# A change to a kernel

A Trainium2 kernel in raw Bass. Each change is traced through the code before it is run; then its result is given, and at the end why.

## The inputs

From the reference program:

~~~python
D_MODEL = 1024
BATCH = 1
SEQ = 256
DEPTH = 1
ATT_Q_HEADS = 8
ATT_KV_HEADS = 2
ATT_HEAD_DIM = 64
WINDOW = 128
ATT_BLOCK = 128
GLA_HEADS = 4
GLA_DK = 64
GLA_DV = 128
GLA_GATE_RANK = 16
GLA_GATE_NORMALIZER = 16.0
GLA_CHUNK = 64
N_EXPERTS = 32
TOP_K = 4
D_EXPERT = 1024
SWIGLU_LIMIT = 7.0
SWIGLU_ALPHA = 1.702
MOE_BLOCK = 128
NORM_EPS = 1e-6
ATT_WIDTH = ATT_Q_HEADS * ATT_HEAD_DIM
ATT_KV_WIDTH = ATT_KV_HEADS * ATT_HEAD_DIM
GLA_K_WIDTH = GLA_HEADS * GLA_DK
GLA_V_WIDTH = GLA_HEADS * GLA_DV
MIX_WIDTH = ATT_WIDTH + GLA_V_WIDTH
IN_SPLITS = (ATT_WIDTH, ATT_KV_WIDTH, ATT_KV_WIDTH, GLA_K_WIDTH, GLA_K_WIDTH, GLA_V_WIDTH, GLA_V_WIDTH, GLA_GATE_RANK)
IN_WIDTH = 2 * ATT_WIDTH + 2 * ATT_KV_WIDTH + 2 * GLA_K_WIDTH + 2 * GLA_V_WIDTH + GLA_GATE_RANK - ATT_WIDTH
D_FF = 2816
A_HEADS = 8
A_HEAD_DIM = 64
A_WIDTH = A_HEADS * A_HEAD_DIM
MOBA_BLOCK = 256
MOBA_TOPK = 3
Q_CHUNK = 64
G_GROUPS = 8
G_CHUNK = 128
G_WIDTH = 512
G_GROUP_DIM = G_WIDTH // G_GROUPS
def setup_inputs(seed=0):
    out = dict(first_inputs(seed))
    for name, value in second_inputs(seed + 1).items():
        if name != "x":
            out[name + "_2"] = value
    return out
def setup_inputs(seed=0):
    import zlib
    import numpy as np
    out = dict(_drawn_inputs(seed))
    spreads = {}
    factors = {'g_post_mix': 4.626,
     'g_post_ffn': 8.0,
     'g_gla_norm': 2.715,
     'sinks': 4.359,
     'b_router': 3.606,
     'b_mlp1': 7.807,
     'b_mlp2': 8.0,
     'ffn1_norm_2': 2.792,
     'mix_norm_2': 2.812,
     'gmlp_ln_g_2': 8.0,
     'gmlp_ln_b_2': 45.82,
     'gmlp_b_s_2': 3.798,
     'b_gate_2': 8.0,
     'ffn2_norm_2': 3.149}
    for name, (base, spread) in spreads.items():
        noise = np.random.default_rng([zlib.crc32(name.encode()), seed]).standard_normal(out[name].shape)
        drawn = base * np.exp(spread * noise) if base else spread * noise
        out[name] = __import__('jax').numpy.asarray(drawn.astype(out[name].dtype))
    for name, factor in factors.items():
        out[name] = (out[name] * factor).astype(out[name].dtype)
    return out
~~~

## The kernel

This version passes the check below. Parts that the changes do not touch are left out, as marked.

~~~python
import itertools
from contextlib import ExitStack
import numpy as np
import concourse.bass as bass
from concourse import mybir
F32 = mybir.dt.float32
F32R = mybir.dt.float32r
BF16 = mybir.dt.bfloat16
I32 = mybir.dt.int32
U32 = mybir.dt.uint32
A = mybir.AluOpType
F = mybir.ActivationFunctionType
# ... lines 13 to 20 left out
NE = 32
SPARE = 20
LATE_ROWS = 12
# ... lines 24 to 35 left out
class Sig:
    def __init__(self, sem, names):
        self.sem, self.n = sem, 0
        self.count = {name: i + 1 for i, name in enumerate(names)}
        assert len(self.count) == len(names)
    def __call__(self, *name):
        return self.sem, self.count[name if len(name) > 1 else name[0]]
    def hit(self, *name):
        self.n += 1
        assert self.count[name if len(name) > 1 else name[0]] == self.n, (name, self.n)
        return self.sem, 1
class Ring:
    def __init__(self, sems):
        self.sems, self.uses, self.loads = sems, [0] * len(sems), {}
    def plan(self, slot, *key):
        self.uses[slot] += 1
        self.loads[key] = slot, slot, 16 * self.uses[slot]
    def plan_second(self, slot, first, *key):
        self.loads[key] = slot, *self.loads[first][1:]
    def slot(self, *key):
        return self.loads[key][0]
    def __call__(self, *key):
        _, by, value = self.loads[key]
        return self.sems[by], value
    def hit(self, *key):
        return self.sems[self.loads[key][1]], 16
# ... lines 62 to 65 left out
W2_ORDER = (0, 2, 1, 3)
W1_ORDER = (0, 2, 4, 6, 1, 3, 5, 7)
def moe_loads():
    out = []
    for e in range(NE):
        single = range(8) if e < 6 else (6, 7) if e == NE - 1 else ()
# ... lines 72 to 78 stand in the diff
BY_TOKEN = ((0, 0), (0, 1), (1, 0), (1, 1))
BY_COLUMN = ((0, 0), (1, 0), (0, 1), (1, 1))
def ffn_units(n):
    first = [("gate", 0), ("up", 0), ("gate", 1), ("up", 1)]
    first += [("down", 0), ("gate", 2)] if n == 1 else [("gate", 2), ("down", 0)]
# ... lines 84 to 105 left out
def build(nc, I, out):
    with ExitStack() as ctx:
        ctx.enter_context(nc.sbuf_tensor("fence", [128, NW], F32))
        def at(name, off, shape, dt=F32):
# ... lines 110 to 115 left out
            elif len(shape) == 3:
                ap = ap.rearrange("p (a b c) -> p a b c", a=shape[0], b=shape[1])
            return ap
        def sem(name):
            return ctx.enter_context(nc.semaphore(name))
        def sig(name, *names):
            return Sig(sem(name), list(names))
        def f32(ap):
            return ap.bitcast(F32)
        def two(ap):
            return ap.rearrange("p (x n) -> p x n", x=2)
        bank = [ctx.enter_context(nc.psum_tensor(f"bank{i}", [128, 512], F32)) for i in range(8)]
        P = RING * SLOT
        Q = P + 136
        SC = Q + 4032
        S13, S14, S15 = PLACE[13], PLACE[14], PLACE[15]
        ring = Ring([sem(f"ring{i}") for i in range(RING + 1)])
        pair_of = {s: at(f"w{s}", PLACE[s], [2 * SLOT]) for s in MOE_SLOTS[0::2]}
        slot = {s: pair_of[MOE_SLOTS[i // 2 * 2]][:, i % 2 * SLOT:i % 2 * SLOT + SLOT] for i, s in enumerate(MOE_SLOTS)}
        slot[SIDE] = at(f"w{SIDE}", SC + 13056, [SLOT])
        FIRST_SLOTS = (4, 5, 6, 7, 8, 9, 1, 2, 3)
        first_loads = [("ada", 0, kt) for kt in range(8)]
        first_loads += [("win", 2), ("win", 0), ("win", 1), ("ada", 1, 0), ("ada", 1, 1), ("win", 3), ("ada", 1, 2),
                        ("ada", 1, 3), ("win", 4), ("ada", 1, 4), ("ada", 1, 5), ("win", 5), ("ada", 1, 6),
                        ("ada", 1, 7), ("win", 6), ("ada", 2, 0), ("ada", 2, 1), ("ada", 2, 2), ("win", 7),
                        ("ada", 2, 3), ("ada", 2, 4), ("ada", 2, 5), ("win", 8), ("ada", 2, 6), ("ada", 2, 7)]
        first_loads += [("wout", j) for j in range(4)]
        for i, key in enumerate(first_loads):
            ring.plan(FIRST_SLOTS[i % 9], *key)
# ... lines 145 to 150 stand in the diff
        for i, (name, s, _, _) in enumerate(LOADS2):
            ring.plan(SLOTS2[i % 6], name, s)
        pk = at("pk", P, [PK_N])
        ident = at("ident", Q + 512, [128])
# ... lines 155 to 224 left out
        wl = {j: at(f"wl{j}", PLACE[ring.slot("win", j)], [8, 256], F32R) for j in SPLIT}
        win = {j: slot[ring.slot("win", j)].rearrange("p (a b) -> p a b", a=8) for j in range(9)}
        OUT_H = (10, 12, 0, 11)
        woh = [at(f"woh{j}", PLACE[i], [2, 1024], F32R) for j, i in enumerate(OUT_H)]
        wol = [at(f"wol{j}", PLACE[ring.slot("wout", j)], [2, 1024], F32R) for j in range(4)]
        wout = [two(slot[ring.slot("wout", j)]) for j in range(4)]
# ... lines 231 to 249 left out
        SGT = at("SGT", SC + 6656, [2, 256])
        glu, sg, lin = [at(n, SC + 7296 + 512 * i, [512]) for i, n in enumerate(("glu", "sg", "lin"))]
        aT = at("aT", SC + 8832, [4, 128])
        ysb0 = at("ysb0", SC + 15104, [2, 512])
        SGT0 = at("SGT0", P + 128, [2, 256])
        ysb = at("ysb", SC + 9344, [2, 512])
# ... lines 256 to 269 left out
        acc = [[bank[2], bank[3]], [bank[4], bank[5]]]
        UG, UL, Y, M = bank[0], bank[1], bank[6], bank[7]
# ... lines 272 to 317 left out
        d_pk, d_x, d_wup, d_b2, d_pk2, d_ws, d_ln, d_bs, d_fn = [
            sem(n) for n in ("d_pk", "d_x", "d_wup", "d_b2", "d_pk2", "d_ws", "d_ln", "d_bs", "d_fn")]
        d_b1 = [sem("d_b1_0"), sem("d_b1_1")]
        d_out = {tc: sem(f"d_out{tc[0]}{tc[1]}") for tc in BY_TOKEN}
# ... lines 322 to 339 left out
        sg_p = sig("sg_p", *range(NE // 2))
        scat_p = sig("scat_p", *range(1, LATE_ROWS // 2), 0, *range(LATE_ROWS // 2, NE // 2 - 1),
# ... lines 342 to 377 left out
        ys_v = sig("ys_v", *range(NE))
# ... lines 379 to 424 left out
        ys_s = sig("ys_s", *range(NE))
        SGT_s = sig("SGT_s", *range(NE // 2))
# ... lines 427 to 454 left out
        xstep, xturn = sem("xstep"), sem("xturn")
# ... lines 456 to 462 left out
        def half(x):
            return slice(64 * x, 64 * x + 64)
        pair = [(bank[0], bank[1]), (bank[2], bank[3])]
        def pe_first(pe):
            def ada(q, k0, k1):
# ... lines 468 to 470 left out
                for kt in range(k0, k1):
                    pe.wait_ge(*ring("ada", q, kt))
                    w = slot[ring.slot("ada", q, kt)]
                    for j in range(4):
                        mm = pe.matmul(bk[32 * j:32 * j + 32, :], cs[:, kt, :], w[:, 512 * j:512 * j + 512],
                                       start=(kt == 0), stop=(kt == 7), skip_group_check=True,
                                       tile_position=(0, 32 * j))
# ... lines 478 to 514 left out
            def qk(c):
# ... lines 516 to 525 left out
                for x, bk in enumerate(pair[c % 2]):
                    pe.matmul(bk[:, 0:128], qT[half(x), c, 0:128], kT[half(x), 0:128], start=False, stop=True,
                              skip_group_check=True)
                for x, bk in enumerate(pair[c % 2]):
                    mm = pe.matmul(bk[:, 128:384], qT[half(x), c, 128:256], kT[half(x), :], start=False, stop=True,
                                   skip_group_check=True)
# ... lines 532 to 570 left out
            pe.wait_ge(*ring("win", 2))
# ... lines 572 to 674 left out
            for h in range(4):
                for t in range(2):
# ... lines 677 to 679 left out
                    for n in (2 * t, 2 * t + 1):
                        if n:
                            mm = pe.matmul(o[:, 64 * (n % 2):64 * (n % 2) + 64], St[:, h // 2, n - 1, :],
                                           qe[:, h % 2, h // 2, 64 * n:64 * n + 64], start=False, stop=True,
                                           skip_group_check=True)
# ... lines 685 to 719 left out
            def clear(t):
                for d in range(2):
                    pe.matmul(bank[2 + 2 * t + d][:, :], zb[0:32, :],
                              identb[0:32].unsqueeze(1).to_broadcast([32, 4, 128]), start=True, stop=True,
                              skip_group_check=True)
            def route(t):
                if t == 0:
                    pe.wait_ge(*rterm_v("wrg"))
                for kt in range(8):
# ... lines 729 to 731 left out
                    mm = pe.matmul(bank[t][32 * j:32 * j + 32, 0:128], wrg[:, kt, :],
                                   x1T[:, kt, 128 * t:128 * t + 128], start=(kt < 4), stop=(kt >= 4),
                                   skip_group_check=True, tile_position=(0, 32 * j))
# ... lines 735 to 742 left out
            for a in range(2):
                for h in range(2):
                    mm = pe.matmul(bank[7][half(h), 16 * a:16 * a + 16], ident[:, a:128:2],
                                   gs2.rearrange("p v k -> p (v k)"), start=True, stop=True, skip_group_check=True,
                                   tile_position=(0, 64 * h))
# ... lines 748 to 808 left out
        def pe_moe(pe):
            x_registers(pe, "pe")
            def bias(e):
# ... lines 812 to 818 left out
                for Ub, o in ((UG, 0), (UL, 1)):
                    for j in range(2):
                        pe.matmul(Ub[half(j), :], sel[:, e:e + 1].to_broadcast([96, 64]),
                                  b1[:, 1024 * j + o:1024 * j + 1024:2], start=True, stop=False,
                                  skip_group_check=True, tile_position=(0, 64 * j))
            def gather_part(e, B, k0, k1):
# ... lines 825 to 827 left out
                for n, (kt, p, t) in enumerate(todo):
# ... lines 829 to 833 left out
                    mm = pe.matmul(B[:, 64 * (kt - k0):64 * (kt - k0) + 64], xb[:, p, t, 128 * kt:128 * kt + 128],
                                   Sb[e % 2][:, t, :], start=(n == 0), stop=(n == len(todo) - 1),
                                   skip_group_check=True)
                return mm
            def gather(e):
                if e == 0:
# ... lines 840 to 843 left out
                    gather_part(0, Y, 4, 8).then_inc(*gath_p.hit(0))
# ... lines 845 to 851 left out
            def gates(p):
                pe.wait_ge(*SG_g(2 * p + 1))
                pe.wait_ge(*ys_s(2 * p))
                pe.wait_ge(*ys_v(2 * p))
                for x in range(2):
                    for t in range(2):
# ... lines 858 to 863 stand in the diff
                for n, kt in enumerate(W1_ORDER if e == 0 else range(8)):
                    if e == 0 and n == 0:
# ... lines 866 to 871 stand in the diff
                        for j in range(2):
                            mm = pe.matmul(Ub[half(j), :], xT[e % 2][:, kt % 2 * 4 + kt // 2, :], w[:, 1024 * j + o:1024 * j + 1024:2],
                                           start=False, stop=(kt == 7), skip_group_check=True,
                                           tile_position=(0, 64 * j))
                        if kt == 7 and o == 0:
                            mm.then_inc(*w1_p.hit(e, "gate"))
                    mm.then_inc(*w1_p.hit(e, kt))
            def add_bias2():
                pe.wait_ge(*gates_v("G"))
                pe.wait_ge(*xTm_v(SPARE))
                for j in range(4):
                    mm = pe.matmul(M[32 * j:32 * j + 32, 0:128], Gt[:, j // 2, :], ident, start=True, stop=True,
                                   skip_group_check=True, tile_position=(0, 32 * j))
                mm.then_inc(*late_p.hit("gT"))
                pe.wait_ge(d_b2, 64)
                pe.wait_ge(*late_v("gT"))
                for j in range(4):
                    r = slice(32 * j, 32 * j + 32)
# ... lines 890 to 908 stand in the diff
                        pe.wait_ge(*gt2_s(i))
                    pe.wait_ge(*glu_v(f"a{i}", e))
                    for c in (2 * i, 2 * i + 1):
                        mm = pe.transpose(Ub[:, 128 * (c % 2):128 * (c % 2) + 128],
                                          lin[:, 256 * i + c % 2:256 * i + 256:2], ident)
                    mm.then_inc(*aT_p.hit(e, i))
                if e % 2:
                    pe.wait_ge(*SGT_s(e // 2))
                elif e:
                    pe.wait_ge(*ys_s(e - 1))
                    pe.wait_ge(*ys_v(e - 1))
                for n, f in enumerate((0, 1, 4, 5, 2, 3, 6, 7)):
                    j, c = divmod(f, 4)
                    if n % 4 == 0:
# ... lines 923 to 928 stand in the diff
                        mm = pe.matmul(Y[r, :], aT[:, c, half(j)], w[:, f % 2, 512 * d:512 * d + 512],
                                       start=(n == 0), stop=(n == 7), skip_group_check=True,
                                       tile_position=(0, r.start))
                    if f % 2:
                        mm.then_inc(*w2_p.hit(e, f // 2))
            def x_up(e):
                pe.wait_ge(xstep, XS["gather"])
                for kt in range(8):
                    for n in range(6):
                        t, p = divmod(n, 3)
                        pe.matmul(M[:, 32 * kt:32 * kt + 32], xb[:, p, t, 128 * kt:128 * kt + 128], Sx[:, t, :],
                                  start=(n == 0), stop=(n == 5), skip_group_check=True)
# ... lines 941 to 943 left out
                for j in range(4):
                    pe.matmul(Y[32 * j:32 * j + 32, :], sel[:, e:e + 1].to_broadcast([96, 32]),
                              b1[:, 512 * j:512 * j + 512], start=True, stop=False, skip_group_check=True,
                              tile_position=(0, 32 * j))
                pe.wait_ge(xstep, XS["up"])
                for kt in range(8):
                    pe.wait_ge(*ring("w1", e, kt))
                    for j in range(4):
                        mm = pe.matmul(Y[32 * j:32 * j + 32, :], xTx[:, kt % 2 * 4 + kt // 2, :],
                                       slot[ring.slot("w1", e, kt)][:, 512 * j:512 * j + 512], start=False,
                                       stop=(kt == 7), skip_group_check=True, tile_position=(0, 32 * j))
                mm.then_inc(xstep, 1)
            def x_down(e):
                pe.wait_ge(xstep, XS["turn"])
                for c in range(2):
                    mm = pe.transpose(Y[:, 128 * c:128 * c + 128], lx[:, c:256:2], ident)
                mm.then_inc(xstep, 1)
                pe.wait_ge(xstep, XS["down"])
                for f in range(8):
# ... lines 963 to 968 stand in the diff
                                       start=(f == 0), stop=(f == 7), skip_group_check=True,
                                       tile_position=(0, 32 * d))
                mm.then_inc(xstep, 1)
                for h in range(2):
                    pe.wait_ge(xstep, XS[f"scat{h}"])
                    for t in range(2):
                        for d in (h, h + 2):
                            mm = pe.matmul(acc[t][d // 2][:, 256 * (d % 2):256 * (d % 2) + 256],
                                           SGTx[32 * d:32 * d + 32, 128 * t:128 * t + 128],
                                           yx[32 * d:32 * d + 32, :], start=False, stop=True, skip_group_check=True,
                                           tile_position=(32 * d, 0))
# ... lines 980 to 992 left out
            def extra_passes(e):
                c, past = regs["pe"]
                nc.switch_bb(f"pe_extra{e}", parent=at_test[e])
                if e:
                    pe.wait_ge(*ys_s(e - 1))
                    pe.wait_ge(*ys_v(e - 1))
# ... lines 999 to 1015 left out
            x_count(pe, "pe", 0)
            for e in range(NE):
                extra(e)
                gemm1(e)
# ... lines 1020 to 1032 stand in the diff
                if e == SPARE + 2:
                    pe.wait_ge(*late_v("diag"))
                    for i, Ub in enumerate((UG, UL)):
                        pe.wait_ge(*glu_v(("glu", "lin")[i], e))
# ... lines 1037 to 1043 stand in the diff
        def wcols(w, part, nk):
            return w.rearrange("p (k n) -> p k n", n=128)[:, part * nk:part * nk + nk]
        def ffn_jobs(n):
            jobs = [("gate", 0), ("up", 0), "spread", ("gate", 1), ("after", 0), ("up", 1), ("after", 1)]
            if n == 2:
# ... lines 1049 to 1057 left out
        def pe_second(pe):
# ... lines 1059 to 1078 left out
            def rows(key, bks, h, l, k, first, last, order=BY_TOKEN, low=None, end=None):
                wh_, wl_ = split_done(key), None
                for t, c in order:
                    tt, cc = slice(128 * t, 128 * t + 128), slice(512 * c, 512 * c + 512)
                    o = bks[2 * t + c][:, :]
                    pe.matmul(o, h[:, k, tt], wh_[:, cc], start=first, stop=False, skip_group_check=True)
                    if wl_ is None:
                        wl_ = split_done(key, low=True)
                    pe.matmul(o, h[:, k, tt], wl_[:, cc], start=False, stop=False, skip_group_check=True)
                    if low and (t, c) == order[0]:
                        pe.wait_ge(*low)
                    mm = pe.matmul(o, l[:, k, tt], wh_[:, cc], start=False, stop=last, skip_group_check=True)
# ... lines 1091 to 1105 left out
            def turned(norm, bks, new_x, free):
# ... lines 1107 to 1121 left out
            def ffn(n, spread_bank, spread_free, gu_free, down_free, order):
                norm = f"ffn{n}"
                for job in ffn_jobs(n):
                    if job == "spread":
                        spread(norm, spread_bank, spread_free)
                        continue
                    w, f = job
                    if w == "after":
                        continue
# ... lines 1131 to 1144 left out
            pe.wait_ge(*ys_s(NE - 1))
            pe.wait_ge(*ys_v(NE - 1))
# ... lines 1147 to 1170 left out
            def qk(c):
# ... lines 1172 to 1183 left out
                for t in range(2):
                    for x, bk in enumerate(bks):
                        mm = pe.matmul(bk[:, 128 * t:128 + 256 * t], kq[half(x), c, 1, 128 * t:128 * t + 128],
                                       kq[half(x), c, 0, 0:128 + 128 * t], start=False, stop=True,
                                       skip_group_check=True)
# ... lines 1189 to 1209 left out
            def spatial(i):
                pe.wait_ge(*kq_v(2 + i))
                for y in range(2):
                    for t in range(2):
                        if y == 0 and i == 0:
                            pe.wait_ge(*mix_g("nx", t))
                        for x in range(2):
                            g_ = 4 * i + 2 * y + x
                            mm = pe.matmul(bank[4 + i][half(x), 256 * y + 128 * t:256 * y + 128 * t + 128],
                                           vn[:, t, 64 * g_:64 * g_ + 64], wsT[:, g_, :], start=True, stop=True,
                                           skip_group_check=True, tile_position=(0, 64 * x))
# ... lines 1221 to 1260 left out
        def dve_first(v):
# ... lines 1262 to 1470 left out
            for h in range(2):
                turned = bank[7][half(h), 0:32].rearrange("p (a v i b) -> p a v i b", a=2, v=2, b=2)
                v.tensor_copy(gsx[half(h)].rearrange("p v (a i) -> p a v i", a=2),
                              turned[:, :, :, :, h]).then_inc(*rterm_v.hit("gsx", h))
# ... lines 1475 to 1514 left out
            def part(t, a, *name):
                v.wait_ge(*part_s("hi", t))
                v.scalar_tensor_tensor(two(tmp1[:, t])[:, a], parity(t)[:, a], ss[:, 14 + t:15 + t],
                                       two(xb[:, 0, t])[:, a], A.mult, A.subtract).then_inc(*route_v.hit("part", *name))
# ... lines 1519 to 1650 left out
        def dve_second(v):
# ... lines 1652 to 1686 left out
                    v.tensor_scalar(RS(t, 3), RS(t, 2), -0.5, None, A.mult).then_inc(*rstd_v.hit(name, "half", t))
# ... lines 1688 to 1698 left out
            def turned(norm, bks):
# ... lines 1700 to 1716 left out
            def ffn(n):
                def after(f):
# ... lines 1719 to 1723 left out
                    v.tensor_tensor(z_, two(bk[:, :]), rs2, A.mult).then_inc(*ffn_v.hit(n, "z", f))
# ... lines 1725 to 1752 left out
            def factor_start(t):
# ... lines 1754 to 1756 left out
                v.tensor_scalar(RS(t, 3), RS(t, 2), -0.5 / 1024, -0.5 * EPS, A.mult, A.add).then_inc(*facm_v.hit(t, "half"))
            def factor_end(t):
                v.wait_ge(*facm_v(t, "half"))
# ... lines 1760 to 1788 left out
            def zu_out(i):
                v.wait_ge(*rsb_s("mix"))
                v.wait_ge(*unit_p(U["zu", 2 * i + 1]))
                v.tensor_tensor(zuT[:, 2 * i:2 * i + 2, :], two(bank[i][:, :]), rs2, A.mult).then_inc(*zv_v.hit("zu", i))
# ... lines 1793 to 1930 left out
            def sums(t):
# ... lines 1932 to 1934 left out
                v.tensor_scalar(RS(t, 3), RS(t, 2), -0.5 / 1024, -0.5 * EPS, A.mult,
                                A.add).then_inc(*fin_v.hit("half", t))
            def factor(t):
                v.wait_ge(*fin_v("half", t))
# ... lines 1939 to 1956 left out
        def act_first(s):
# ... lines 1958 to 1974 left out
            for k in range(2):
                s.wait_ge(*h1_s(4 * k + 1))
                s.wait_ge(*h1_v(4 * k + 3))
                s.activation(hh[:, 4 * k:4 * k + 4], h1T[:, 4 * k:4 * k + 4], F.Copy).then_inc(*hh_s.hit(k))
            def highs(j):
                n = SPLIT.index(j)
                s.wait_ge(*ring("win", j))
                if n > 1:
                    s.wait_ge(*win_p(SPLIT[n - 2], 1))
                for c in range(2):
                    cc = slice(128 * c, 128 * c + 128)
                    s.activation(wh[n % 2][:, :, cc], win[j][:, :, cc], F.Copy).then_inc(*wh_s.hit(j, c))
# ... lines 1987 to 2002 left out
            def turned_half(c):
# ... lines 2004 to 2006 left out
                s.activation(PT[:, 1, :], pair[c % 2][1][:, 0:384], F.Copy).then_inc(*PT_s.hit(c))
            def values_high(c):
                s.wait_ge(*pv_p(c))
                s.activation(mixh[0][:, c], pair[c % 2][0][:, 0:256], F.Copy).then_inc(*pvh_s.hit(c))
            highs(0)
            s.wait_ge(*win_p(2, 0))
            s.activation(kT, bank[6][:, 0:256], F.Copy).then_inc(*kq_s.hit("kT"))
# ... lines 2014 to 2039 left out
            s.activation(gk, bank[4][:, :].rearrange("p (c n) -> p c n", c=2), F.Copy).then_inc(*gate_s.hit("gk"))
# ... lines 2041 to 2047 left out
            s.activation(klt, bank[6][:, :].rearrange("p (t h c) -> p t h c", t=2, h=2),
                         F.Copy).then_inc(*gate_s.hit("klt"))
# ... lines 2050 to 2052 left out
            s.activation(gv[:, 0, :], bank[7][:, :], F.Copy).then_inc(*gate_s.hit("gv"))
            values_high(2)
            def gain(i):
                s.wait_ge(*gla_p(f"gt1_{i}"))
                s.activation(gt1b[:, 512 * i:512 * i + 512], bank[6][:, :], F.Copy).then_inc(*gt1_s.hit(i))
            def bias_high(i):
                s.wait_ge(d_b1[i], 16)
                s.activation(b1[0:32, 1024 * i:1024 * i + 1024], bh[i], F.Copy).then_inc(*b1_s.hit("hi", i))
            def bias_mid(i):
# ... lines 2062 to 2066 left out
                s.activation(bm, bh[i], F.Copy).then_inc(*b1_s.hit("bm", i))
                s.wait_ge(*b1_s("bm", i))
                s.activation(b1[32:64, 1024 * i:1024 * i + 1024], bm, F.Copy).then_inc(*b1_s.hit("mid", i))
            def bias_low(i):
                s.wait_ge(*b1_g("s", i))
                s.activation(b1[64:96, 1024 * i:1024 * i + 1024], bh[i], F.Copy).then_inc(*b1_s.hit("lo", i))
            def silu(j):
                c = slice(512 * j, 512 * j + 512)
                s.wait_ge(*win_p(7 + j, 1))
                s.activation(gg[:, c], bank[6 + j][:, :], F.Copy).then_inc(*silu_s.hit("gf", j))
# ... lines 2077 to 2079 left out
            def out_high(kt):
                j, k = divmod(kt, 2)
                s.wait_ge(*ring("wout", j))
                s.wait_ge(*win_p(7 if kt < 2 else 8, 1))
                s.activation(woh[j][:, k], wout[j][:, k], F.Copy).then_inc(*woh_s.hit(kt))
# ... lines 2085 to 2105 left out
            for i in range(2):
# ... lines 2107 to 2113 left out
                s.activation(mixh[1][:, 2 * i:2 * i + 2], mixT[:, 4 + 2 * i:6 + 2 * i],
                             F.Copy).then_inc(*normed_s.hit("hi", i))
# ... lines 2116 to 2142 left out
            def columns(t):
                s.wait_ge(*x1T_p(t, 1))
                s.activation(x1T[:, 4:8, 128 * t:128 * t + 128], tb[t][:, :].rearrange("p (k n) -> p k n", k=4),
                             F.Copy).then_inc(*x1T_s.hit(t))
            def part_high(t):
                s.wait_ge(*res_s("rs2", t))
                s.activation(two(xb[:, 0, t]), parity(t), F.Copy,
# ... lines 2150 to 2156 left out
            s.activation(xb[:, 1, 0], tmp1[:, 0, :], F.Copy).then_inc(*part_s.hit("mid", 0))
# ... lines 2158 to 2162 left out
            for i in range(2):
                c = slice(512 * i, 512 * i + 512)
                s.wait_ge(*route_v("part", 1, i))
                s.activation(xb[:, 1, 1, c], tmp1[:, 1, c], F.Copy).then_inc(*part_s.hit("mid", 1, i))
# ... lines 2167 to 2169 left out
        def act_moe(s):
            x_registers(s, "act")
            def x_pass(e):
# ... lines 2173 to 2175 left out
                s.activation(aTx, Y[:, 0:256].rearrange("p (c n) -> p c n", c=2), F.Copy).then_inc(xstep, 1)
                s.wait_ge(xstep, XS["y"])
                s.activation(yx, M[:, 0:256], F.Copy).then_inc(xstep, 1)
            def extra(e):
# ... lines 2180 to 2196 stand in the diff
                        s.activation(gt2b[:, 512 * i:512 * i + 512], Ub[:, :], F.Copy).then_inc(*gt2_s.hit(i))
                if e == NE - 1:
                    s.preload_act_table_set("natural_log_exp_and_others")
                for i, Ub in enumerate((UG, UL)):
                    s.wait_ge(*aT_p(e, i))
                    s.activation(aT[:, 2 * i:2 * i + 2], Ub[:, 0:256].rearrange("p (c n) -> p c n", c=2),
                                 F.Copy).then_inc(*aT_s.hit(e, i))
                if e < NE - 1:
                    rows_out(s, e)
        def rows_out(s, e):
            s.wait_ge(*w2_p(e, W2_ORDER[-1]))
            if e == 0:
                s.wait_ge(*gates_v("G"))
            if e > 3:
                s.wait_ge(*scat_p(e // 2 - 1))
            r = half(e % 2)
            s.activation((ysb if e > 1 else ysb0)[r, 0, :], Y[r, :], F.Copy).then_inc(*ys_s.hit(e))
        def act_second(s):
            made = 0
            def highs(n):
                nonlocal made
                for key in UNIT_KEYS[made:n]:
                    k = U[key]
                    (name, i, _, _), x = HALF[key]
                    if x == 0:
                        s.wait_ge(*ring(name, i))
                    if k >= UNITS:
                        s.wait_ge(*unit_p(k - UNITS))
                    elif k >= 3:
                        s.wait_ge(*scat_p(1, 1))
                    else:
                        s.wait_ge(*w1_p(NE - 1, 7))
                    s.activation(Wh[k % UNITS], unit_src(key), F.Copy).then_inc(*hi_s.hit(key))
# ... lines 2230 to 2237 left out
            def turned(norm, bks):
                if norm == "ffn1":
                    s.wait_ge(d_pk2, 16)
                for b in range(4):
                    s.wait_ge(*turned_p(norm, b))
                    for k in (2 * b, 2 * b + 1):
                        s.activation(nh[:, k, :], bks[b][:, 256 * (k % 2):256 * (k % 2) + 256], F.Copy,
# ... lines 2245 to 2249 left out
            def spread(norm, bk):
# ... lines 2251 to 2253 left out
                elif norm == "ffn2":
                    s.wait_ge(*lg_v(7))
                s.activation(rsb, bk[:, 0:256], F.Copy).then_inc(*rsb_s.hit(norm))
            def ffn(n, spread_bank):
                def after(f):
# ... lines 2259 to 2264 left out
                    s.activation(ah[:, i, :], act[:, p, :], F.Copy).then_inc(*ffn_s.hit(n, "ah", f))
                for job in ffn_jobs(n):
                    if job == "spread":
                        spread(f"ffn{n}", spread_bank)
                        continue
# ... lines 2270 to 2276 left out
            rows_out(s, NE - 1)
            highs(1)
            def squares(t, i):
                s.wait_ge(*scat_p(t, i))
                s.activation(accq[t][i], acc[t][i][:, :], F.Square, accum_out=RS(t, i)).then_inc(*accq_s.hit(t, i))
# ... lines 2282 to 2293 left out
            turned("ffn1", (bank[6], bank[7], bank[0], bank[1]))
# ... lines 2295 to 2319 left out
            def turned_half(c):
# ... lines 2321 to 2323 left out
                s.activation(PT2[:, 1, :], two_sets(c)[1][:, 0:384], F.Copy).then_inc(*PT_s.hit(4 + c))
            def values_high(c):
                s.wait_ge(*pv_p(4 + c))
                s.activation(oh[:, c, :], two_sets(c)[0][:, 0:256], F.Copy).then_inc(*pvh_s.hit(4 + c))
            def spatial(i):
                s.wait_ge(*spat_v("mul", i))
                s.activation(gh[:, 2 * i:2 * i + 2, :].rearrange("p c n -> p (c n)"), gm[:, 512 * i:512 * i + 512],
                             F.Copy).then_inc(*spat_s.hit(i))
# ... lines 2332 to 2345 left out
            for k in range(8):
                highs(U["v", k] + 5)
                if k == 7:
                    for t in range(2):
                        s.wait_ge(*rstd_v("mix", "f2", t))
                        s.wait_ge(*unit_p(U["v", 7]))
                        s.activation(vn[:, t, :], vb[2 * t + 1][:, :], F.Copy, scale=RS(t, 5)).then_inc(*zv_s.hit(t))
# ... lines 2353 to 2365 left out
            def merged_high(c):
                s.wait_ge(*mrg_v("m", c))
                s.activation(mh[:, c, :], mg[c % 2], F.Copy).then_inc(*mh_s.hit(c))
# ... lines 2369 to 2390 left out
            def scaled(i):
                s.wait_ge(*fin_v("f", 0))
                s.wait_ge(*mix_g("y", i))
                s.activation(yb2[i], yb2[i], F.Copy, scale=RS(0, 5)).then_inc(*fin_s.hit(f"out{i}"))
# ... lines 2395 to 2402 left out
        def pool_first(g_):
# ... lines 2404 to 2438 left out
            for x in range(2):
                g_.wait_ge(*gla_g(*(("qe", 0) if x else ("qm",))))
                g_.tensor_tensor(qe[half(x), x], gq[half(x)], E0[half(x)], A.mult).then_inc(*gla_g.hit("qe", x))
# ... lines 2442 to 2467 left out
        def pool_moe(g_):
# ... lines 2469 to 2490 left out
            for e in range(NE):
# ... lines 2492 to 2496 left out
                if e > 1:
                    g_.wait_ge(*sg_p(e // 2 - 1))
# ... lines 2499 to 2542 left out
        def sp_first(sp):
            sp.dma_start(pk, I["pk"]).then_inc(d_pk, 16)
            sp.dma_start(x1, I["x"]).then_inc(d_x, 16)
            def load(*key):
                if key[0] == "ada":
                    _, q, kt = key
                    src = I["w_ada"][128 * kt:128 * kt + 128, 2048 * q:2048 * q + 2048]
                    dst = slot[ring.slot(*key)]
                else:
                    src = I["w_in" if key[0] == "win" else "w_out"][key[1]]
                    dst = slot[ring.slot(*key)].rearrange("p (a b) -> p a b", a=src.shape[1])
                sp.dma_start(dst, src).then_inc(*ring.hit(*key))
# ... lines 2555 to 2564 left out
            sp.dma_start(wup, I["w_up"]).then_inc(d_wup, 16)
# ... lines 2566 to 2589 left out
            for i in range(2):
                sp.dma_start(bh[i], I["b_mlp1"][:, 1024 * i:1024 * i + 1024]).then_inc(d_b1[i], 16)
# ... lines 2592 to 2595 left out
            after_win(7, "wout", 2)
            after_ada(2, 3, "wout", 3)
        def sp_moe(sp):
            room = {5: ada_p(2, 4), 6: ada_p(2, 5), 7: win_p(8, 1), 8: ada_p(2, 6), 9: ada_p(2, 7), 13: gla_p("oo"),
                    14: mod_v(2), 1: out_p(1, 1), 10: out_p(1, 1), 2: out_p(3, 1), 12: out_p(3, 1), 3: out_p(5, 1),
                    0: out_p(5, 1), 4: out_p(7, 1), 11: out_p(7, 1), SIDE: out_p(7, 1), 15: res_v("x1", 1)}
# ... lines 2602 to 2607 stand in the diff
                        sp.wait_ge(*gla_p("oo"))
                else:
                    kind0, e0, k0 = held[places[-1]]
                    sp.wait_ge(*(w1_p if kind0 == "w1" else w2_p)(e0, k0))
                for p, k in zip(places, ks):
                    held[p] = kind, e, k
                w, k = slot[places[0]], ks[0]
                if kind == "w2":
                    src = I["w_mlp2"][e, 256 * k:256 * k + 256, :].rearrange("(p a) n -> p (a n)", a=2)
                elif len(ks) == 2:
                    w = pair_of[places[0]]
                    src = I["w_mlp1"][e, 128 * k:128 * k + 256, :].rearrange("(p a) n -> p (a n)", a=2)
# ... lines 2620 to 2625 stand in the diff
                    sp.wait_ge(*route_p("cnt"))
                    for j in range(4):
                        src = I["b_mlp2"][:, 512 * (j % 2):512 * (j % 2) + 512]
# ... lines 2629 to 2635 stand in the diff
                    sp.wait_ge(*(w1_p if kind == "w1" else w2_p)(e, k))
                else:
                    _, _, *keys = LOADS2[i - 6]
                    sp.wait_ge(*hi_s(keys[1]))
                    for key in keys:
                        sp.wait_ge(*(lo_g if key in POOL_UNITS else lo_v)(key))
                sp.dma_start(two(slot[ring.slot(name, s)]), I[name][s]).then_inc(*ring.hit(name, s))
                if (name, s) == ("ffn1_w_down", 10):
                    sp.wait_ge(*scat_p(1, 1))
                    sp.dma_start(wsT, I["w_s"]).then_inc(d_ws, 16)
                    sp.wait_ge(*x2_v("x", 1, 1))
                    sp.dma_start(lnb.rearrange("p a b -> p (a b)"),
                                 I["ln"].partition_broadcast(128)).then_inc(d_ln, 16)
                    for x in range(2):
                        sp.dma_start(bsb[half(x)], I["b_s"][x].partition_broadcast(64)).then_inc(d_bs, 16)
            sp.wait_ge(*unit_p(U["wo", 7]))
            sp.wait_ge(*ml_v(7))
            sp.dma_start(fnb, I["final"].partition_broadcast(128)).then_inc(d_fn, 16)
            def put(t, c, src):
                sp.dma_start(out[128 * t:128 * t + 128, 512 * c:512 * c + 512], src).then_inc(d_out[t, c], 16)
# ... lines 2656 to 2685 left out
        def _(pe):
# ... lines 2687 to 2691 left out
            for e in range(NE):
                extra_passes(e)
            nc.switch_bb("pe_done", parent=last)
def lay_out(I):
# ... lines 2696 to 2699 left out
    one = {k: v[0] for k, v in I.items() if k != "final_norm_2"}
# ... lines 2701 to 2717 left out
    for k in ("b_mlp1", "b_mlp2", "w_mlp1", "w_mlp2"):
        o[k] = asc(one[k])
    two = {k[:-2]: v for k, v in one.items() if k.endswith("_2")}
    o["pk2"] = asc(np.concatenate([col(two[k]) for k in ("ffn1_norm", "mix_norm", "ffn2_norm", "b_gate")], axis=1))
# ... lines 2722 to 2760 left out
~~~

## The check

Each version is built for the chip and then run in the instruction-level simulator with its race detector on. The run must end, and the outputs must be finite and agree with the reference within bounds. A version can fail by a data race, a semaphore race, a deadlock, NaN or inf, wrong values, a read of memory that it has not written, or a refusal by the build. The simulator fills memory that was never written with NaN and refuses most reads of bytes that still belong to an earlier tile. The race detector takes semaphore waits and drains, with what follows from them, as order. Queue order serves between TensorE's matmuls and transposes, except in the row-tile case below; on another engine it does not order a compute instruction's write after an earlier compute instruction's read, whatever the distance. It also counts as data races, when nothing orders them, two engines on one PSUM bank and 32-partition quadrant, reads included; two matmuls from different row tiles of one tiling mode into one bank and quadrant; and two Pool instructions in which different Q7 cores both read or both write the same 16 partitions, the cores being counted from each operand's start partition. A wait on an engine's compute instruction covers its earlier compute instructions. Most reads of SBUF or PSUM bytes last written under another tensor's name are refused, padding included.

## Change 1, to the kernel above

~~~diff
--- before.py
+++ after.py
@@ -72,7 +72,7 @@
         out += [("w1", e, (k,)) if k in single else ("w1", e, (k, k + 1))
                 for k in (range(8) if e else W1_ORDER) if k in single or k % 2 == 0]
         out += [("w2", e, (k,)) for k in W2_ORDER]
-    return out
+    return out + [("w2b", NE - 1, (W2_ORDER[-1],))]
 MOE_LOADS = moe_loads()
 SLOTS2 = (5, 6, 7, 8, 9, 10)
 PAIRS = [("g", 0), ("kq", 0), ("kq", 1), ("g", 1), ("kq", 2), ("g", 2), ("kq", 3)] + [("g", s) for s in range(3, 8)]
@@ -145,6 +145,9 @@
         at_first = MOE_SLOTS[:15] + (SIDE,) + MOE_SLOTS[15:]
         slots = itertools.chain(at_first * (SIDE_LOADS // 17), itertools.cycle(MOE_SLOTS))
         for kind, e, ks in MOE_LOADS:
+            if kind == "w2b":
+                ring.plan(ring.slot("w2", e, ks[0]), kind, e, ks[0])
+                continue
             ring.plan(next(slots), kind, e, ks[0])
             for k in ks[1:]:
                 ring.plan_second(next(slots), (kind, e, ks[0]), kind, e, k)
@@ -858,6 +861,28 @@
                         mm = pe.transpose(Y[:, 256 * x + 128 * t:256 * x + 128 * t + 128],
                                           SG[:, t, 64 * x:64 * x + 128], ident)
                 mm.then_inc(*sg_p.hit(p))
+            def scatter(p):
+                pe.wait_ge(*SGT_s(p))
+                pe.wait_ge(*ys_s(2 * p + 1))
+                pe.wait_ge(*ys_v(2 * p + 1))
+                for t in range(2):
+                    for d in range(2):
+                        turned, y = (SGT, ysb) if p else (SGT0, ysb0)
+                        mm = pe.matmul(acc[t][d][:, :], turned[:, d, 128 * t:128 * t + 128], y[:, d, :], start=False,
+                                       stop=True, skip_group_check=True)
+                mm.then_inc(*scat_p.hit(p))
+            def scatter_one(e):
+                if e % 2 == 0:
+                    pe.wait_ge(*SGT_s(e // 2))
+                pe.wait_ge(*ys_s(e))
+                pe.wait_ge(*ys_v(e))
+                for t in range(2):
+                    for d in range(2):
+                        r = half(d ^ e % 2)
+                        mm = pe.matmul(acc[t][d][:, :], SGT[r, d, 128 * t:128 * t + 128], ysb[r, d, :], start=False,
+                                       stop=True, skip_group_check=True, tile_position=(r.start, 0))
+                        if e % 2:
+                            mm.then_inc(*scat_p.hit(t, d))
             def gemm1(e):
                 if e:
                     bias(e)
@@ -866,6 +891,12 @@
                         pe.wait_ge(*xT_v("first"))
                     elif n == (0 if e else 4):
                         pe.wait_ge(*xT_v(e))
+                    if (e, kt) == (NE - 2, 2):
+                        scatter(e // 2 - 1)
+                    elif (e, kt) == (NE - 1, 2):
+                        gates(e // 2)
+                    elif (e, kt) == (NE - 1, 4):
+                        scatter_one(NE - 2)
                     pe.wait_ge(*ring("w1", e, kt))
                     w = slot[ring.slot("w1", e, kt)]
                     for Ub, o in ((UG, 0), (UL, 1)):
@@ -890,19 +921,6 @@
                     mm = pe.matmul(acc[j // 2][j % 2][:, :], gT[r, :], b2[r, :], start=False, stop=True,
                                    skip_group_check=True, tile_position=(32 * j, 0))
                 mm.then_inc(*late_p.hit("b2"))
-            def scatter(p):
-                pe.wait_ge(*SGT_s(p))
-                pe.wait_ge(*ys_s(2 * p + 1))
-                pe.wait_ge(*ys_v(2 * p + 1))
-                for t in range(2):
-                    for d in range(2):
-                        turned, y = (SGT, ysb) if p else (SGT0, ysb0)
-                        mm = pe.matmul(acc[t][d][:, :], turned[:, d, 128 * t:128 * t + 128], y[:, d, :], start=False,
-                                       stop=True, skip_group_check=True)
-                        if p == NE // 2 - 1:
-                            mm.then_inc(*scat_p.hit(t, d))
-                if p < NE // 2 - 1:
-                    mm.then_inc(*scat_p.hit(p))
             def gemm2(e):
                 for i, Ub in enumerate((UG, UL)):
                     if e == SPARE + 2:
@@ -923,6 +941,8 @@
                         pe.wait_ge(*aT_s(e, n // 4))
                     if f % 2 == 0:
                         pe.wait_ge(*ring("w2", e, f // 2))
+                    elif ("w2b", e, (f // 2,)) == MOE_LOADS[-1]:
+                        pe.wait_ge(*ring("w2b", e, f // 2))
                     w = two(slot[ring.slot("w2", e, f // 2)])
                     for d in range(2):
                         r = half(d ^ e % 2)
@@ -963,6 +983,8 @@
                     j, c = divmod(f, 2)
                     if c == 0:
                         pe.wait_ge(*ring("w2", e, j))
+                    elif ("w2b", e, (j,)) == MOE_LOADS[-1]:
+                        pe.wait_ge(*ring("w2b", e, j))
                     for d in range(4):
                         mm = pe.matmul(M[32 * d:32 * d + 32, 0:256], aTx[:, c, 32 * j:32 * j + 32],
                                        two(slot[ring.slot("w2", e, j)])[:, c, 256 * d:256 * d + 256],
@@ -1020,13 +1042,13 @@
                 extra_end(e)
                 if e == SPARE:
                     add_bias2()
-                if e > 2 and e % 2 == 0:
+                if 2 < e < NE - 2 and e % 2 == 0:
                     scatter(e // 2 - 1)
                 if e == LATE_ROWS:
                     scatter(0)
                 if e + 1 < NE:
                     gather(e + 1)
-                if e % 2:
+                if e % 2 and e < NE - 1:
                     gates(e // 2)
                 if e + 1 < NE:
                     x_count(pe, "pe", e + 1)
@@ -1037,7 +1059,7 @@
                         pe.matmul(Ub[:, :], ones, diag2[:, 4 * i:4 * i + 4, :], start=True,
                                   stop=True).then_inc(*late_p.hit("gt2", i))
                 gemm2(e)
-            scatter(NE // 2 - 1)
+            scatter_one(NE - 1)
             return extra_passes
         GATES = gate_units()
         FIRST_GATE = U[GATES[0]]
@@ -2180,17 +2202,21 @@
                 with s.While(x_more(s, "act")):
                     x_pass(e)
                     x_end(s, "act")
+            def turned_gates(e):
+                s.wait_ge(*sg_p(e // 2))
+                if e > 3:
+                    s.wait_ge(*scat_p(e // 2 - 1))
+                s.activation(SGT if e > 1 else SGT0, two(Y[:, :]), F.Copy).then_inc(*SGT_s.hit(e // 2))
             s.wait_ge(*route_v("cnt"))
             for e in range(NE):
                 x_count(s, "act", e)
                 extra(e)
+                if e == NE - 1:
+                    turned_gates(e)
                 s.wait_ge(*glu_v("glu", e))
                 s.activation(sg, glu, F.Sigmoid, scale=ALPHA).then_inc(*sg_s.hit(e))
-                if e % 2:
-                    s.wait_ge(*sg_p(e // 2))
-                    if e > 3:
-                        s.wait_ge(*scat_p(e // 2 - 1))
-                    s.activation(SGT if e > 1 else SGT0, Y[:, :].rearrange("p (x n) -> p x n", x=2), F.Copy).then_inc(*SGT_s.hit(e // 2))
+                if e % 2 and e < NE - 1:
+                    turned_gates(e)
                 if e == SPARE + 2:
                     for i, Ub in enumerate((UG, UL)):
                         s.wait_ge(*late_p("gt2", i))
@@ -2602,6 +2628,10 @@
             held = {}
             for i, (kind, e, ks) in enumerate(MOE_LOADS):
                 places = [ring.slot(kind, e, k) for k in ks]
+                if kind == "w2b":
+                    r, = places
+                    sp.dma_start(slot[r][:, 1024:2048], I["w_mlp2"][e, 256 * ks[0] + 1:256 * ks[0] + 256:2, :]).then_inc(*ring.hit(kind, e, ks[0]))
+                    continue
                 if places[0] not in held:
                     sp.wait_ge(*room[places[0]])
                     if places[0] == 14:
@@ -2620,6 +2650,8 @@
                 else:
                     o = 256 * (k // 2)
                     src = I["w_mlp1"][e, o + k % 2:o + 256:2, :]
+                if (kind, e, ks) == MOE_LOADS[-2]:
+                    w, src = w[:, 0:1024], src[:, 0:1024]
                 sp.dma_start(w, src).then_inc(*ring.hit(kind, e, k))
                 if i == 16:
                     sp.wait_ge(*b1_s("lo", 1))
@@ -2629,7 +2661,7 @@
                         sp.dma_start(b2[32 * j:32 * j + 32], src).then_inc(d_b2, 16)
                     sp.dma_start(pk2, I["pk2"]).then_inc(d_pk2, 16)
         def sp_second(sp):
-            last_moe = {ring.slot(kind, e, k): (kind, e, k) for kind, e, ks in MOE_LOADS for k in ks}
+            last_moe = {ring.slot(kind, e, k): (kind, e, k) for kind, e, ks in MOE_LOADS[:-1] for k in ks}
             for i, (name, s, first, last) in enumerate(LOADS2):
                 if i < 6:
                     kind, e, k = last_moe[SLOTS2[i]]
~~~

### Trace

1. The diff, hunk by hunk.
 - `moe_loads` appends `("w2b", 31, (3,))`, since `W2_ORDER[-1]` is 3.
 - The ring plan gives `w2b` the slot and semaphore of `("w2", 31, 3)`, with one more use.
 - `scatter` moves up, and its `(t, d)` hits go. `scatter_one(e)` is new: 64-row tiles, `acc` (banks 2 to 5), `SGT`, `ysb`, `scat_p`.
 - `gemm1` gets `scatter(14)` before kt 2 of e=30, `gates(15)` before kt 2 of e=31, and `scatter_one(30)` before kt 4 of e=31.
 - `gemm2` and `x_down` add a wait on `ring("w2b", ...)` for the odd half of the last load.
 - The PE main loop drops the late `scatter(14)` and `gates(15)`, and ends in `scatter_one(31)`.
 - ACT gets `turned_gates`, which for e=31 comes before the sigmoid.
 - SP splits the last w2 load into two DMAs. `last_moe` skips the new entry.

2. Counts of `scat_p`. The printed names are 1..5, 0, 6..14, then a part left out that must hold the four `(t, d)`. `scatter(14)` hits 14 in `gemm1(30)`, after 13, which is hit at e=28. `scatter_one(30)` hits nothing because `e % 2` is 0. `scatter_one(31)` hits (0,0), (0,1), (1,0), (1,1), the same order as the old `scatter(15)`. `sg_p` and `SGT_s` keep 15 last. No order assertion fails.

3. Do the halves in `scatter_one` match the data? `gemm2` puts column half d in `Y[half(d ^ e%2)]`, and `rows_out` copies `Y[half(e%2)]` to `ysb[r, 0]`. For e=30 the expert sits in `ysb[0:64, 0]` and `ysb[64:128, 1]`; for e=31 in `ysb[64:128, 0]` and `ysb[0:64, 1]`. `gates` transposes `SG[:, t, 64x:64x+128]`: x=0 gives (even, odd). The full-array `scatter` needs x=1 to give (odd, even), which matches. `r = half(d ^ e % 2)` picks the right rows in both operands. The DVE copy into `ysb` is left out, but the old `scatter` fixes its layout. Values agree.

4. Does moving `gates(15)` deadlock? PE waits for `SG_g(31)`, `ys_s(30)` and `ys_v(30)` before kt 2 of e=31. ACT emits `ys_s(30)` at the end of its e=30 trip, waiting for `w2_p(30, 3)`, already issued by PE. `extra_passes(31)` also waits for `ys_v(30)`, and that wait comes before `gemm1(31)`, so DVE must reach it without that gemm. Pool waits for `sg_p(14)`, hit at e=29; its other waits are left out. ACT then waits in `turned_gates(31)` for `sg_p(15)` and `scat_p(14)`, both ahead of PE's wait for `SGT_s(15)` at kt 4. No cycle in the printed lines.

5. Is Y (bank 6) safe? `gates(15)` writes it after both readers of expert 30 are done, by `ys_s(30)` and `ys_v(30)`. ACT reads it after `sg_p(15)`. `gemm2(31)` overwrites it after `pe.wait_ge(*SGT_s(e // 2))`, since e is odd. The open groups of `gemm1` lie in banks 0 and 1, so a clear of bits in bank 6 leaves them alone. Closed, when expert 31 takes no extra pass.

6. SGT and ysb reuse. `turned_gates(31)` overwrites SGT after `scat_p(14)`, so `scatter(14)` has read it. `rows_out(30)` also waits for `scat_p(14)`. Writes of ysb for e=31 fall in the half-blocks that `scatter_one(30)` does not read (step 3). Closed.

7. Row tiles into one bank. `scatter_one(30)` writes `acc[t][0]` from row tile 0, and `scatter_one(31)` writes it from row tile 64. The same holds, swapped, for `acc[t][1]`. Is there order? The second waits for `ys_s(31)`, which follows `w2_p(31, 3)`, a PE increment issued after `scatter_one(30)`. A wait covers the earlier instructions, so these are ordered. Within one call the four matmuls go to four banks. `scatter(14)` and any extra pass of an earlier expert lie before `gates(15)`, whose `sg_p(15)` leads through ACT to `SGT_s(15)`, which `scatter_one(30)` waits for. Closed.

8. Do the four `scat_p` increments, from alternating row tiles, make a semaphore race? The Trainium skill, on TensorE, says matmuls complete in program order, also when packed by row. Both operands start at the same partition, 0 or 64, matching `tile_position`. Closed.

9. Addresses of the split load. `src` for k=3 views rows 768..1023 as `[128, 2048]`; `src[:, 0:1024]` is rows 768, 770, ..., 1022, sent to `w[:, 0:1024]`. The second DMA reads rows 769 to 1023 by 2, 128 rows, into `slot[r][:, 1024:2048]`. `two(slot)[:, f % 2]` reads these halves for f=6 and f=7. Shapes and bytes are right.

10. Semaphore values of the split load. `ring.plan(slot, ...)` for `w2` makes `uses` some n, value 16n. The `w2b` plan makes it n+1 on the same slot, value 16n + 16. `hit` returns `self.sems[self.loads[key][1]], 16`, the same semaphore for both DMAs. With n-1 earlier uses done, it stands at 16n - 16 before the two.

11. Does anything hold the second DMA until the first has landed or been seen? For `w2`, SP waits for the slot's previous reader, then runs `sp.dma_start(w, src)`. The `if i == 16` part does not apply to the last items. The next trip is `w2b`: it computes `places`, issues its `dma_start`, and `continue`s, with no `wait_ge`. So both can be in flight on one semaphore.

12. Who waits in between? In `gemm2(31)` the order is f = 0, 1, 4, 5, 2, 3, 6, 7. At f=6, `pe.wait_ge(*ring("w2", e, f // 2))` asks for 16n. At f=7 the new line asks for 16n + 16. The total is sound, but the first is an intermediate value. The Trainium skill's DMA page says DMA completion is not FIFO per issuing engine, and that two DMAs in flight on one semaphore let early completions of the later one fill the count of the earlier. The wait for 16n can thus be met by increments of `w2b` while rows of `w2` are missing. Being on the same SP queue is no order.

13. Could earlier loads excuse this? Other reuses of a slot among the MoE loads wait for `(w1_p if kind0 == "w1" else w2_p)(e0, k0)`, a PE increment that follows PE's wait for the previous load. The group `d_b2` is awaited only at its total, 64. The new pair has neither protection. `x_down(31)` has the same intermediate wait if an extra pass is taken.

14. Remaining places. `last_moe` over `MOE_LOADS[:-1]` still names `("w2", 31, 3)`, and `w2_p(31, 3)` follows f=7, so second-phase loads are ordered after both halves are read. Later ring values come from the same `uses` count, so they include the extra 16.

15. Weighing. The scatter and gates moves close by `SGT_s(15)`, `scat_p(14)` and `w2_p(31, 3)` when expert 31 takes no extra pass. The fault met is the wait for 16n on the ring semaphore, which increments of either unordered DMA can meet; it exists on every schedule, as nothing between the two `dma_start` calls waits. A read of the first half before it lands would follow from it, but the ambiguous wait is the cause and the expected report. The forecast is a semaphore race; the main doubt is whether the detector treats two DMAs of one queue as ordered.

Verdict before the run: it fails with a semaphore race (chance of passing: 13 in 100).

### Result

The version failed with a semaphore race.

~~~text
SemaphoreRace: PE (I-13591) waits for semaphore $103 ring3 >= 240, which can be met by SP (I-905) (incremented it to 240) and also by SP (I-906) (incremented it to 256): on hardware the wait may pass after either.
~~~

## Trying a fix

Steps 11 and 12 already found this: I-905 and I-906 are the `w2` and `w2b` loads issued back to back, both on `ring3`. PE's I-13591 is the wait for the first half at 240, which the increment to 256 can also meet. `x_down` has the same pair of waits.

~~~diff
--- before.py
+++ after.py
@@ -147,5 +147,5 @@
         for kind, e, ks in MOE_LOADS:
             if kind == "w2b":
-                ring.plan(ring.slot("w2", e, ks[0]), kind, e, ks[0])
+                ring.plan_second(ring.slot("w2", e, ks[0]), ("w2", e, ks[0]), kind, e, ks[0])
                 continue
             ring.plan(next(slots), kind, e, ks[0])
@@ -943,5 +943,5 @@
                         pe.wait_ge(*ring("w2", e, f // 2))
                     elif ("w2b", e, (f // 2,)) == MOE_LOADS[-1]:
-                        pe.wait_ge(*ring("w2b", e, f // 2))
+                        pe.wait_ge(d_b2, 80)
                     w = two(slot[ring.slot("w2", e, f // 2)])
                     for d in range(2):
@@ -985,5 +985,5 @@
                         pe.wait_ge(*ring("w2", e, j))
                     elif ("w2b", e, (j,)) == MOE_LOADS[-1]:
-                        pe.wait_ge(*ring("w2b", e, j))
+                        pe.wait_ge(d_b2, 80)
                     for d in range(4):
                         mm = pe.matmul(M[32 * d:32 * d + 32, 0:256], aTx[:, c, 32 * j:32 * j + 32],
@@ -2631,5 +2631,5 @@
                 if kind == "w2b":
                     r, = places
-                    sp.dma_start(slot[r][:, 1024:2048], I["w_mlp2"][e, 256 * ks[0] + 1:256 * ks[0] + 256:2, :]).then_inc(*ring.hit(kind, e, ks[0]))
+                    sp.dma_start(slot[r][:, 1024:2048], I["w_mlp2"][e, 256 * ks[0] + 1:256 * ks[0] + 256:2, :]).then_inc(d_b2, 16)
                     continue
                 if places[0] not in held:
~~~

The second half now counts on `d_b2`, from 64 to 80, so `ring3` ends at 240 and each wait has its own meaning. SP issues it only after the slot's previous reader, which follows PE's `d_b2` wait for 64 at expert 20, so that wait is not ambiguous. No semaphore is added. Left-out waits on `d_b2`, and faults in the moved scatters that the first message hid, are the remaining risks. Chance of passing: 84 in 100.

The patched version passed the check.

The pass confirms that a separate count removes the ambiguous wait; the patched version was not run on a chip. The patch cures the fault: each half is awaited at a value that only its own arrival completes, with no wait added on SP, so both loads may still overlap. It gives up only the exclusive use of `d_b2` by the bias loads. The order claimed after expert 20 rests partly on the left-out slot table. The `x_down` hunk is not proven alone.

## Why change 1 failed

The deciding rule comes from the Trainium skill's DMA page: completion is not FIFO per issuing engine, and two DMAs in flight on one semaphore can satisfy the first wait early. Before the change one whole DMA made the last raise of this slot's semaphore, so no later increment could fill its count. By that page a chip could read stale weights at f=6; not run.

The trace in hindsight. The forecast was right. Steps 11 and 12 decided it.

Step 14 is false where it says "Later ring values come from the same `uses` count, so they include the extra 16". The message names `ring3`, and `SLOTS2 = (5, 6, 7, 8, 9, 10)` has no slot 3. No second-phase load uses that semaphore, so what the step says of the order after `("w2", 31, 3)` has no load to apply to.

Step 10's n is 15. The result settles step 15's doubt: one SP queue does not order the two DMAs for the checker. Steps 3 and 4 leaned on left-out DVE and Pool lines. The message of the failing run alone does not clear the moves of steps 4 to 8; the patched version keeps them and passed.

To carry over. When two DMAs, such as the halves of a split load, have separate waits, check whether both raise the same semaphore while in flight. If they do, the wait for the first value does not prove that the first DMA has landed, even with both on one queue.
